# A change to a kernel

A Trainium2 kernel in raw Bass. Each change is traced through the code before it is run; then its result is given, and at the end why.

## The inputs

From the reference program:

~~~python
D_MODEL = 1024
BATCH = 1
SEQ = 512
DEPTH = 2
CHUNK = 64
SB_HEADS = 4
SB_HEAD_DIM = 64
SB_BLOCK = 128
GDN_HEADS = 4
GDN_HEAD_DIM = 128
GDN_CONV = 4
SC_WIDTH = 256
SC_CONV = 3
D_FF = 2816
PLE_DIM = 256
LN_EPS = 1e-5
NORM_EPS = 1e-6
ALPHA = (2 * DEPTH) ** 0.25
BETA = (8 * DEPTH) ** -0.25
SB_WIDTH = SB_HEADS * SB_HEAD_DIM
GDN_WIDTH = GDN_HEADS * GDN_HEAD_DIM
MIX_WIDTH = SB_WIDTH + GDN_WIDTH + SC_WIDTH
OFF_SB = 3 * SB_WIDTH
OFF_GDN_QKV = OFF_SB + 3 * GDN_WIDTH
OFF_GDN_Z = OFF_GDN_QKV + GDN_WIDTH
OFF_GDN_A = OFF_GDN_Z + GDN_HEADS
OFF_GDN_B = OFF_GDN_A + GDN_HEADS
IN_COLS = OFF_GDN_B + 3 * SC_WIDTH
HEAD_DIM = 128
N_MEM_TOK = 256
MEM_HEADS = 4
MEM_W = MEM_HEADS * HEAD_DIM
A_GROUPS = ((128, 1), (512, 4), (2048, 16))
N_A_GROUPS = len(A_GROUPS)
A_HEADS = 8
A_W = A_HEADS * HEAD_DIM
B_Q_HEADS = 8
B_KV_HEADS = 2
B_GROUP = B_Q_HEADS // B_KV_HEADS
B_W = B_Q_HEADS * HEAD_DIM
B_KV_W = B_KV_HEADS * HEAD_DIM
MIX_W = A_W
BRANCH_W = MIX_W + MEM_W
def setup_inputs(seed=0):
    out = dict(first_inputs(seed))
    for name, value in second_inputs(seed + 1).items():
        if name != "x":
            out[name + "_2"] = value
    return out
def setup_inputs(seed=0):
    import zlib
    import numpy as np
    out = dict(_drawn_inputs(seed))
    spreads = {}
    factors = {'gdn_norm_w': 8.0,
     'ple_b_gate': 8.0,
     'norm_g_2': 8.0,
     'mem_norm_g_2': 8.0,
     'mem_qn_g_2': 8.0,
     'mem_kn_g_2': 8.0,
     'qn_a_2': 8.0,
     'kn_a_2': 8.0,
     'qn_b_2': 8.0,
     'kn_b_2': 8.0}
    for name, (base, spread) in spreads.items():
        noise = np.random.default_rng([zlib.crc32(name.encode()), seed]).standard_normal(out[name].shape)
        drawn = base * np.exp(spread * noise) if base else spread * noise
        out[name] = __import__('jax').numpy.asarray(drawn.astype(out[name].dtype))
    for name, factor in factors.items():
        out[name] = (out[name] * factor).astype(out[name].dtype)
    return out
~~~

## The kernel

This version passes the check below. Parts that the changes do not touch are left out, as marked.

~~~python
from collections import namedtuple
from contextlib import ExitStack, contextmanager
import numpy as np
import concourse.bass as bass
from concourse import mybir
P = 128
S = 512
D = 1024
DC = D // P
DEPTH = 2
FF = 2816
FFC = FF // P
# ... lines 13 to 18 left out
RING = 4
UNIT = 1024
MIX_TILES = 28
N_MEM = 256
# ... lines 23 to 50 left out
M_ONES, M_IDENT, M_UPPER, M_SUFFIX, M_DIAG, M_LEVEL = range(6)
# ... lines 52 to 56 left out
class Link:
    def __init__(self, eng, sem):
        self.eng, self.sem, self.n = eng, sem, 0
    def __call__(self, ins):
        ins.then_inc(self.sem, 1)
        self.n = self.n + 1
        self.eng.wait_ge(self.sem, self.n)
# ... lines 64 to 86 left out
def build(nc, T):
    g = Chip()
    with ExitStack() as ctx:
# ... lines 90 to 100 left out
        g.Y, _ = place("Y", (P, DC, S), F32)
        g.XH, _ = place("x_hi", (P, DC, S), F32R)
        g.XL, _ = place("x_lo", (P, DC, S), F32R)
        g.T, _ = place("T", (P, 7, S), F32)
        g.vec, _ = place("vec", (P, N_VEC), F32)
# ... lines 106 to 112 left out
        def over(name, shape, dt, kib):
            t, off = place(name, shape, dt, arena + kib * 1024)
            assert off + int(np.prod(shape[1:])) * (2 if dt == BF16 else 4) <= end, name
            return t
# ... lines 117 to 137 left out
        g.VV = over("v_tok", (P, 3, 4, S), F32, 0)
        g.QR = over("qk", (P, 2, 6, S), F32, 24)
        g.O = over("o", (P, 12, S), F32, 48)
# ... lines 141 to 146 stand in the diff
        g.MEM = over("mem", (P, DC, N_MEM), F32, 48)
        g.MH = over("mem_hi", (P, DC, N_MEM), F32R, 56)
        g.ML = over("mem_lo", (P, DC, N_MEM), F32R, 64)
        g.MK = over("mem_k", (P, 4, N_MEM), F32, 48)
# ... lines 151 to 154 left out
        g.BK = over("b_k", (P, 2, S), F32, 4)
        g.BQ = over("b_q", (P, 8, S), F32, 8)
        g.ps = ctx.enter_context(nc.psum_tensor("ps", [P, 8, S], F32))
# ... lines 158 to 164 stand in the diff
            ab_t gates_in gates_out g_done gcol_mm gcol_done ug_done gb_mm eg_done kd_in kd_out egc_done
            dec_in dec_out kk_mm m_done kt_done kd_done vt_done vb_done c_done xmat_done xcopy_done ymat_done
            e_done qdec_done ks_done r_done vn_mm vn_done o_mm o_copied ds_mm s_done osq_done oss_mm osr_done
            memhi_done memlo_done qraw_done qsq_done qss_mm qrs_done qk_done vcopy_done
            s_mm smax_done p_done pn_done pt_mm ptc_done o_mm2 o_done gate_done silu_g_done gout_done ohi_done olo_done
            rms_done""".split()
        g.s = namedtuple("Semaphores", names)(*(ctx.enter_context(nc.semaphore(n)) for n in names))
        g.raw_landed = [ctx.enter_context(nc.semaphore(f"raw_landed{i}")) for i in range(RING)]
        block = ctx.enter_context(nc.Block())
        block.sync(lambda sp: sync_program(nc, sp, g, T))
# ... lines 175 to 186 left out
    u0, r0 = BASE["AB"][i], R_MEM[i]
# ... lines 188 to 201 left out
    for half in range(2):
# ... lines 203 to 262 left out
ATT_WIDTH = {"mem": N_MEM, "a": 768, "b": S}
# ... lines 264 to 271 left out
SB_START, SB_STEP = 7, 4
# ... lines 273 to 278 left out
def sb_head(v, lag):
    h, rest = divmod(v - SB_START - lag, SB_STEP)
    return h if rest == 0 and 0 <= h < HEADS else None
SB_OFF = (0, 512, 1024, 896)
# ... lines 283 to 302 stand in the diff
        src = w[u, :, :]
        if wait is not None:
            sp.wait_ge(s.lo_ready, wait)
# ... lines 306 to 311 stand in the diff
            sp.wait_ge(s.lo_ready, i * RING + (k - RING + 1))
            sp.dma_start(g.raw[:, k, :], src).then_inc(g.raw_landed[k], 16)
    for u in range(N_UNITS // RING * RING, N_UNITS):
        load(u % RING, u, u - RING + 1)
    for j in range(DC):
        sp.wait_ge(s.y_done, 72 + j + 1)
        sp.dma_start(T["out"][:, j, :], g.Y[:, j, :]).then_inc(s.out_landed, 16)
    sp.wait_ge(s.out_landed, 16 * DC)
def pool_program(nc, pool, g, T):
    s = g.s
    def low(k, ready):
        pool.wait_ge(s.hi_ready, ready)
        pool.tensor_tensor(g.wl[:, k, :], g.raw[:, k, :], g.wh[:, k, :], ALU.subtract).then_inc(s.lo_ready, 1)
    def low_many(u0, u1):
        u = u0
        while u < u1:
            loops = (u1 - u) // RING if u % RING == 0 else 0
            if loops > 1:
                with pool.Fori(u // RING, u // RING + loops) as i:
                    for k in range(RING):
                        low(k, i * RING + (k + 1))
# ... lines 333 to 347 left out
def act_program(nc, act, g, T):
    s, ps, flat = g.s, g.ps, g.flat
    link = Link(act, s.act_link)
    fn = nc.scalar.activation
    eps_ffn, eps_ln, eps_rms, one = (g.small[:, 15, k:k + 1] for k in range(4))
    def vec(name, k, n=1):
        return g.vec[:, VEC[name][0] + k:VEC[name][0] + k + n]
    def log_exp_tables():
        act.preload_act_table_set("natural_log_exp_and_others")
    def hi(u0, i=0):
        k = u0 % RING
        if u0 >= N_UNITS:
            return
        act.wait_ge(g.raw_landed[k], i * 16 + 16 * (u0 // RING + 1))
        if u0 >= RING:
            act.wait_ge(s.unit_done, i * RING + (u0 - RING + 1))
        fn(g.wh[:, k, :], g.raw[:, k, :], ACT.Copy).then_inc(s.hi_ready, 1)
    def hi_many(u0, n):
        loops = n // RING
        if loops > 1:
            with act.Fori(0, loops) as i:
                for k in range(RING):
                    hi(u0 + RING + k, i)
        else:
            loops = 0
        for k in range(loops * RING, n):
# ... lines 374 to 380 stand in the diff
        fn(out, out, ACT.Exp, scale=-0.5).then_inc(sem, 1)
# ... lines 382 to 391 stand in the diff
            act.wait_ge(s.norm_done, 8 * n + j + 1)
            fn(g.Y[:, j, :], g.Y[:, j, :], ACT.Identity, scale=vec("ln_g", 8 * n + j),
               bias=vec("ln_b", 8 * n + j)).then_inc(s.x_done, 1)
            act.wait_ge(s.x_done, 8 * n + j + 1)
            if n < 7:
                fn(g.XH[:, j, :], g.Y[:, j, :], ACT.Copy).then_inc(s.xhi_done, 1)
            else:
                square(X_TURN[0], j, g.Y[:, j, :])
                if j in (2, 4, 6):
                    hi(BASE["A"] + 4 + j // 2)
    def ffn(c, n):
        u0, v0 = BASE[f"in{c}"], BASE[f"out{c}"]
        act.preload_act_table(ACT.Silu)
        with act.Fori(0, FFC // 2) as i:
            for k in range(2):
                act.wait_ge(s.unit_done, i * 4 + (u0 + 2 * k + 1))
                fn(g.T[:, 4 + k, :], ps[:, k, :], ACT.Silu).then_inc(s.silu_done, 1)
                hi(u0 + 2 * k + 4, i)
                act.wait_ge(s.gated_done, i * 2 + (FFC * c + k + 1))
                hi(u0 + 2 * k + 5, i)
        hi_many(v0, FFC // 2)
        hi(v0 + FFC // 2 + 4)
# ... lines 414 to 426 stand in the diff
            if c == 3:
                act.dma_start(g.MEM[:, :, :], T["mem_t"]).then_inc(s.arena_landed, 16)
# ... lines 429 to 431 left out
    def mix_hi(m, k, chunk, src):
        fn(g.XH[:, chunk, :], src, ACT.Copy).then_inc(s.mixhi_done, 1)
    def mixer(m):
        u0 = BASE[f"mix{m}"]
        for v in range(29):
            for t in qk_tiles(v):
                if t >= 3:
                    act.wait_ge(s.qkn_done, 8 * m + t - 2)
                fn(g.T[:, 4 + t % 3, :], g.CV[:, t, :], ACT.Square).then_inc(s.qksq_done, 1)
            hi(u0 + v + 4)
            for t in qk_tiles(v):
                r = g.T[:, 4 + t % 3, :]
                act.wait_ge(s.ss_done, 8 * m + t + 1)
                inv_sqrt(r, ps[:, t % 3, :], 1.0, eps_rms, s.ssr_done)
# ... lines 446 to 460 left out
            if h is not None:
                sp = g.SP[:, h % 2, :]
# ... lines 463 to 467 left out
                fn(sp, sp, ACT.Ln, bias=one).then_inc(s.ln_done, 1)
# ... lines 469 to 472 left out
            if v == SB_START + 3:
# ... lines 474 to 478 left out
                fn(g.small[:, 8, 0:4], vec("a_log", 4 * m, 4), ACT.Exp).then_inc(s.gates_out, 1)
# ... lines 480 to 499 left out
        for e in range(m * (STEPS - NT), (m + 1) * (STEPS - NT)):
# ... lines 501 to 504 left out
            fn(g.XS[:, j % 2, :], ps[:, j % NT, :], ACT.Copy).then_inc(s.xcopy_done, 1)
        log_exp_tables()
        for n in range(NT + 2):
            if n < NT:
# ... lines 509 to 512 left out
                fn(g.VN[:, :], ps[:, 1, :], ACT.Copy).then_inc(s.vn_done, 1)
                act.wait_ge(s.o_mm, 4 * m + n + 1)
                fn(o, ps[:, 2, :].rearrange("p (h q) -> p h q", h=4), ACT.Copy).then_inc(s.o_copied, 1)
                act.wait_ge(s.o_copied, 4 * m + n + 1)
                fn(g.T[:, n, :].rearrange("p (h q) -> p h q", h=4), o, ACT.Square).then_inc(s.osq_done, 1)
            if 1 <= n <= NT:
                act.wait_ge(s.oss_mm, 4 * m + n)
                inv_sqrt(g.T[:, n - 1, :], ps[:, 4, :], 1.0 / P, eps_rms, s.osr_done)
            if n >= 2:
                cols = slice((n - 2) * P, (n - 1) * P)
                act.wait_ge(s.mixsrc_done, 6 * m + 2 + n - 1)
                fn(g.XH[:, 2:6, cols], g.CV[:, 0:4, cols], ACT.Copy).then_inc(s.mixhi_done, 1)
        n, v0 = mixer_norm(m), BASE[f"mixout{m}"]
# ... lines 526 to 546 stand in the diff
                act.wait_ge(s.y_done, 8 * n + j - 1)
            fn(g.T[:, 4 + j % 2, :], ps[:, 4 + j % 4, :], ACT.Sigmoid, bias=vec("ple_b", 8 * l + j))\
                .then_inc(s.sig_done, 1)
# ... lines 550 to 556 stand in the diff
        if r >= 2:
            act.wait_ge(s.qss_mm, r - 1)
        fn(g.T[:, r % 2, 0:width], src, ACT.Square).then_inc(s.qsq_done, 1)
    def qk_rstd(r, width=S):
# ... lines 561 to 563 left out
        inv_sqrt(g.RS[:, r % 2, 0:width], ps[:, 2, 0:width], 1.0 / P, eps_rms, s.qrs_done)
    flat_t = g.T[:, :, :].rearrange("p a b -> p (a b)")
    def group(op):
        e0, n, k = op
        if 1 <= k <= n:
# ... lines 569 to 573 left out
            fn(flat_t[:, 2560:2560 + width], flat[:, 6 * S:6 * S + width], ACT.Copy).then_inc(s.ptc_done, 1)
        if k < n:
# ... lines 576 to 582 left out
            src = buf if kind == "a" else ps[:, 4 + e % 2, 0:width]
            fn(buf, src, ACT.Exp, scale=SCALE, bias=g.small[:, 9, e % 2:e % 2 + 1],
# ... lines 585 to 599 stand in the diff
            for j in range(DC):
                act.wait_ge(s.y_done, 64 + j + 1)
                square(X_TURN[1], j, g.Y[:, j, :])
            for v in range(4):
                hi(u0 + v + 4)
# ... lines 605 to 611 stand in the diff
        for t in range(4, 6):
            hi(u0 + t + 4)
    def attend(i):
# ... lines 615 to 619 left out
        for op in PLANS[i]:
            if not isinstance(op, Unit):
                item(op)
            else:
                for mid in op.mid:
                    item(mid)
                hi(op.u + 4)
                if op.kind == "gate":
# ... lines 628 to 630 left out
                    fn(g.G[:, op.t, :], ps[:, op.t % 2, :], ACT.Copy).then_inc(s.gate_done, 1)
                elif op.r is not None:
                    qk_square(op.r, normed(g, op.r), N_MEM if op.kind == "mem_k" else S)
    def tail(i):
        u0 = BASE["AB"][i] + (U_A, U_B)[i] - 12
        act.preload_act_table(ACT.Silu)
        act.wait_ge(s.gate_done, 12 * i + 12)
        for t in range(13):
# ... lines 639 to 642 left out
            if t >= 1:
                act.wait_ge(s.gout_done, 12 * i + t)
                fn(g.OH[:, t - 1, :], g.O[:, t - 1, :], ACT.Copy).then_inc(s.ohi_done, 1)
            if t >= 6 and t % 2 == 0:
                hi(u0 + t // 2 - 3 + 4)
        if i == 0:
            act.wait_ge(s.olo_done, 12)
            act.dma_start(g.MEM[:, :, :], T["mem_t"]).then_inc(s.arena_landed, 16)
            act.dma_start(g.ROPE[:, :, :], T["rope_b"]).then_inc(s.arena_landed, 16)
        for v in range(4, 12):
            if i == 0 and v == 6:
                act.wait_ge(s.arena_landed, 16 * ARENA_LANDED[1])
                memory_squares(1)
            if i == 0 and v == 8:
# ... lines 657 to 667 stand in the diff
        ffn(2 * l, 4 * l)
        mixer(l)
# ... lines 670 to 675 left out
def dve_program(nc, dve, g, T):
    s, ps, flat = g.s, g.ps, g.flat
    link = Link(dve, s.dve_link)
    v = nc.vector
    ones, ident, upper = g.mat[:, M_ONES, :], g.mat[:, M_IDENT, :], g.mat[:, M_UPPER, :]
    def vec(name, k, n=1):
        return g.vec[:, VEC[name][0] + k:VEC[name][0] + k + n]
# ... lines 683 to 686 left out
    def over_cols(k, n):
        return g.small[:, k, 4 * n:4 * n + 4].unsqueeze(2).broadcast_to([P, 4, P])
# ... lines 689 to 708 stand in the diff
    def norm(n):
        mean, var = g.T[:, 4, :], g.T[:, 6, :]
        def after(j):
            if n < 7:
# ... lines 713 to 729 stand in the diff
    def ffn(c, n):
        u0, v0 = BASE[f"in{c}"], BASE[f"out{c}"]
        with dve.Fori(0, FFC // 2) as i:
            for k in range(2):
# ... lines 734 to 741 left out
                v.tensor_tensor(g.HL[:, j, :].rearrange("p a n -> p (a n)"), g.T[:, 6, :],
                                g.HH[:, j, :].rearrange("p a n -> p (a n)"), ALU.subtract).then_inc(s.hlo_done, 1)
                dve.wait_ge(s.hlo_done, i * 2 + (FFC * c + k + 1))
        for half in range(2):
            for j in range(4 * half, 4 * half + 4):
                dve.wait_ge(s.unit_done, v0 + FFC // 2 + (-(-FFC * (j - 3) // DC) if half else 0))
# ... lines 748 to 756 stand in the diff
        v.tensor_tensor(g.XL[:, chunk, :], src, g.XH[:, chunk, :], ALU.subtract).then_inc(s.mixlo_done, 1)
    def mixer(m):
        u0 = BASE[f"mix{m}"]
        def convolve(t, src):
            def tap(d):
                return vec("conv", 48 * m + 12 * (3 - d) + t)
            link(v.tensor_scalar(g.CV[:, t, :], src, tap(0), None, ALU.mult))
            for d in (1, 2, 3):
                ins = v.scalar_tensor_tensor(out=g.CV[:, t, d:S], in0=src[:, 0:S - d], scalar=tap(d),
                                             in1=g.CV[:, t, d:S], op0=ALU.mult, op1=ALU.add)
# ... lines 767 to 769 left out
        def short_conv(t):
            c, h, b = (g.PR[:, 10 + 3 * t + k, :] for k in range(3))
            def tap(d):
                return vec("sconv", 6 * m + 2 * (2 - d) + t)
# ... lines 774 to 780 left out
        def decays(n):
# ... lines 782 to 784 left out
            v.tensor_tensor(g.small[:, 6, 4 * n:4 * n + 4], heads(ps[:, 0, :])[:, :, P - 1],
                            g.small[:, 5, 4 * n:4 * n + 4], ALU.subtract).then_inc(s.kd_in, 1)
# ... lines 787 to 796 left out
        for w in range(29):
            dve.wait_ge(s.unit_done, u0 + w + 1)
            src = ps[:, mix_bank(w), :]
            if w == 0:
                v.tensor_copy(g.AB[0:8, :], src[0:8, :]).then_inc(s.proj_evac, 1)
            elif V_CONV <= w < V_SC:
                convolve(w - V_CONV, src)
            else:
                k = w - V_SB + 4 if w < V_CONV else w - V_SC + 10 if w < V_Z else w - V_Z
                v.tensor_copy(g.PR[:, k, :], src).then_inc(s.proj_evac, 1)
# ... lines 807 to 824 left out
            if h is not None:
                sp = g.SP[:, h % 2, :]
# ... lines 827 to 835 left out
            if w == SB_START + 4:
                dve.wait_ge(s.gates_out, m + 1)
                ga, sp, gg, beta = (g.small[:, k, :] for k in (0, 2, 3, 4))
# ... lines 839 to 841 left out
                v.tensor_scalar(gg, sp, -1.0, None, ALU.mult).then_inc(s.g_done, 1)
# ... lines 843 to 884 left out
        for j in range(STEPS):
# ... lines 886 to 895 left out
            else:
                bank = 4 + 2 * (k % 2)
# ... lines 898 to 901 left out
                v.tensor_tensor(g.E[:, k, :], g.E[:, k, :], ps[:, bank, :], ALU.subtract).then_inc(s.e_done, 1)
# ... lines 903 to 916 left out
        for n in range(NT):
# ... lines 918 to 923 left out
            else:
                dve.wait_ge(s.ks_done, 3 * m + n)
                link(v.tensor_tensor(heads(g.TM[:, :]), heads(ps[:, 0, :]), over_cols(7, n), ALU.mult))
                v.tensor_tensor(heads(g.RT[:, :]), g.CV[:, 8:12, cols], heads(g.TM[:, :]), ALU.subtract)\
                    .then_inc(s.r_done, 1)
            gated(n)
            if n < NT - 1:
# ... lines 931 to 933 left out
                else:
# ... lines 935 to 937 left out
                    v.tensor_tensor(g.ST[:, :], g.ST[:, :], ps[:, 3, :], ALU.add).then_inc(s.s_done, 1)
                dve.wait_ge(s.s_done, 3 * m + n + 1)
        gated(NT)
        gated(NT + 1)
        n, v0 = mixer_norm(m), BASE[f"mixout{m}"]
        for j in range(DC):
            dve.wait_ge(s.unit_done, v0 + j + 1)
# ... lines 945 to 989 stand in the diff
    def qk_apply(r, x, gain, width=S, rope=None):
        dve.wait_ge(s.qrs_done, r + 1)
        ins = v.scalar_tensor_tensor(out=x, in0=x, scalar=gain, in1=g.RS[:, r % 2, 0:width], op0=ALU.mult,
                                     op1=ALU.mult)
        if rope is not None:
# ... lines 995 to 1004 left out
            ins = v.tensor_tensor(x[0:n, :], x[0:n, :], swap, ALU.add)
# ... lines 1006 to 1012 left out
    def group(op):
        e0, n, k = op
        e = e0 + k
        if k < n:
# ... lines 1017 to 1021 left out
            if kind == "a":
                dve.wait_ge(s.pt_mm, e - 1)
                link(v.tensor_tensor(buf[:, 0:S], flat[:, 4 * S:5 * S], g.MASK[:, c * S:(c + 1) * S], ALU.add))
                link(v.tensor_tensor(buf[:, S:768], flat[:, 5 * S:5 * S + 256], g.MASK[:, 4 * S:4 * S + 256], ALU.add))
# ... lines 1026 to 1034 left out
            v.tensor_scalar(buf, buf, den, None, ALU.mult).then_inc(s.pn_done, 1)
    def memory(i):
        u0, (kb, vb) = BASE["AB"][i], MEM_BANK[i]
# ... lines 1038 to 1044 stand in the diff
        for t in range(2):
            v.tensor_copy(g.MV[:, t, :], ps[:, vb + t, :]).then_inc(s.vcopy_done, 1)
    def norm_tile(r, width):
        x = normed(g, r)
        if r % 56 < 8:
            i = r // 56
            qk_apply(r, x, vec("mem_k" if width == N_MEM else "mem_q", i), width)
        elif r < R_MEM[1]:
            t = (r - R_A) % 6
            qk_apply(r, x, vec("kn_a" if t % 2 else "qn_a", t // 2), rope=32)
        else:
            qk_apply(r, x, vec("kn_b" if r < R_B + 2 else "qn_b", 0), rope=P)
    def attend(i):
# ... lines 1058 to 1063 left out
        for op in PLANS[i]:
            if not isinstance(op, Unit):
                item(op)
            else:
# ... lines 1068 to 1079 left out
                elif op.r is not None:
                    qk_raw(op.r, op.u, normed(g, op.r), op.r % 2, N_MEM if op.kind == "mem_k" else S)
    def tail(i):
        u0 = BASE["AB"][i] + (U_A, U_B)[i] - 12
        for t in range(13):
# ... lines 1085 to 1089 left out
            if t >= 1:
                dve.wait_ge(s.ohi_done, 12 * i + t)
                v.tensor_tensor(g.OL[:, t - 1, :], g.O[:, t - 1, :], g.OH[:, t - 1, :], ALU.subtract)\
# ... lines 1093 to 1098 stand in the diff
                v.tensor_tensor(g.Y[:, j, :], g.Y[:, j, :], ps[:, j, :], ALU.add).then_inc(s.y_done, 1)
    v.memset(g.small[:, 15, 0:1], 4 * LN_EPS).then_inc(s.gated_done, 1)
    v.memset(g.small[:, 15, 1:2], LN_EPS).then_inc(s.consts_done, 1)
# ... lines 1102 to 1104 left out
    dve.wait_ge(s.x_landed, 16)
# ... lines 1106 to 1116 left out
def pe_program(nc, pe, g, T):
    s, ps, flat = g.s, g.ps, g.flat
    mm = nc.tensor.matmul
    ones, ident = g.mat[:, M_ONES, :], g.mat[:, M_IDENT, :]
    def weight(u):
        return g.wh[:, u % RING, :], g.wl[:, u % RING, :]
    def tile(u0, i, out, xh, xl, mid=()):
        wh, wl = weight(u0)
        pe.wait_ge(s.lo_ready, i * RING + (u0 + 1))
        for kc in range(DC):
            if kc == DC // 2:
                for op in mid:
                    item(op)
            c = slice(kc * P, (kc + 1) * P)
            mm(out, wh[:, c], xh[:, kc, :], start=kc == 0, stop=False)
            mm(out, wh[:, c], xl[:, kc, :], start=False, stop=False)
            ins = mm(out, wl[:, c], xh[:, kc, :], start=False, stop=kc == DC - 1)
        ins.then_inc(s.unit_done, 1)
    def first_tiles(q, u0, outs):
        pe.wait_ge(s.lo_ready, u0 + len(outs))
        for kc in range(DC):
            pe.wait_ge(s.xlo_done, 8 * q + kc + 1)
            c = slice(kc * P, (kc + 1) * P)
            for t, out in enumerate(outs):
                wh, wl = weight(u0 + t)
                mm(out, wh[:, c], g.XH[:, kc, :], start=kc == 0, stop=False)
                mm(out, wh[:, c], g.XL[:, kc, :], start=False, stop=False)
                ins = mm(out, wl[:, c], g.XH[:, kc, :], start=False, stop=kc == DC - 1)
                if kc == DC - 1:
                    ins.then_inc(s.unit_done, 1)
    def out_phase(v0, chunks, hi, lo, ready, halves=2):
        per = chunks // 2
        for half in range(halves):
            u0 = v0 + per * half
            def unit(k, i, first, last):
                u = u0 + k
                wh, wl = weight(u)
                pe.wait_ge(s.lo_ready, i * RING + (u + 1))
# ... lines 1155 to 1170 left out
            loops = (per - 2) // RING
            if loops > 1:
                with pe.Fori(0, loops) as i:
                    for k in range(RING):
# ... lines 1175 to 1177 left out
            for k in range(1 + RING * loops, per):
                unit(k, 0, False, k == per - 1)
    def out_tiles(u0):
        for q in range(4 * FFC):
# ... lines 1182 to 1187 left out
            mm(out, wh[:, c], g.HL[:, kc, :], start=False, stop=False)
            ins = mm(out, wl[:, c], g.HH[:, kc, :], start=False, stop=kc == FFC - 1)
# ... lines 1190 to 1205 stand in the diff
            for k in range(2):
                tile(u0 + 2 * k, i, ps[:, k, :], g.XH, g.XL)
                tile(u0 + 2 * k + 1, i, ps[:, 2 + k, :], g.XH, g.XL)
# ... lines 1209 to 1211 left out
        out_phase(v0, FFC, g.HH, g.HL, lambda k, half, i: pe.wait_ge(s.hlo_done, i * 8 + (FFC * c + 2 * k + 2)), 1)
        out_tiles(v0 + FFC // 2)
        stats(n)
    def mixer(m):
        u0 = BASE[f"mix{m}"]
        first_tiles(mixer_norm(m), u0, [ps[:, b, :] for b in range(4)])
        for v in range(4, 29):
            bank = mix_bank(v)
            last = [w for w in range(v) if mix_bank(w) == bank]
            if last:
                pe.wait_ge(s.proj_evac, 29 * m + last[-1] + 1)
            if bank in (4, 5) and v < V_CONV + 3:
                pe.wait_ge(s.sbv_copied, m + 1)
            tile(u0 + v, 0, ps[:, bank, :], g.XH, g.XL)
# ... lines 1226 to 1265 left out
            for t in qk_tiles(v):
# ... lines 1267 to 1271 left out
                mm(ps[:, t % 3, :], ones, g.T[:, 4 + t % 3, :], start=True, stop=True).then_inc(s.ss_done, 1)
# ... lines 1273 to 1277 left out
            if v >= V_DECAY:
# ... lines 1279 to 1286 left out
                mm(ps[:, 0, :], ones, g.T[:, n, :], start=True, stop=True).then_inc(s.gb_mm, 1)
# ... lines 1288 to 1347 left out
        def output_sum(n):
# ... lines 1349 to 1351 left out
            mm(ps[:, 4, :], ones, g.T[:, n, :], start=True, stop=True).then_inc(s.oss_mm, 1)
# ... lines 1353 to 1397 left out
        for j in range(3, DC):
            if j >= 4:
                pe.wait_ge(s.y_done, 8 * n + j - 3)
            tile(v0 + j, 0, ps[:, OUT_BANK[j % 4], :], g.XH, g.XL)
        stats(n)
    def ple(l):
        n, u0 = 4 * l + 3, BASE[f"ple{l}"]
        def projection(half):
            u = u0 + 3 + 2 * half
# ... lines 1407 to 1413 left out
                    ins = mm(ps[:, jj, :], wl[:, c], g.PH[:, kk, :], start=False, stop=kk == 1)
            ins.then_inc(s.unit_done, 1)
# ... lines 1416 to 1428 stand in the diff
    def value_unit(u, v, kks, width, hi, lo, cols, bank, mid=(), freed=None):
        wh, wl = weight(u)
        pe.wait_ge(s.lo_ready, u + 1)
        for kk in range(kks):
# ... lines 1433 to 1438 left out
            for t, c in enumerate(cols):
                if first and freed is not None:
                    pe.wait_ge(s.vcopy_done, freed + t + 1)
                out = ps[:, bank + t, 0:width]
                mm(out, hi[:, kc, c], wh[:, w], start=first, stop=False)
                mm(out, hi[:, kc, c], wl[:, w], start=False, stop=False)
                ins = mm(out, lo[:, kc, c], wh[:, w], start=False, stop=last)
# ... lines 1446 to 1510 left out
    def memory(i):
        u0, (kb, vb) = BASE["AB"][i], MEM_BANK[i]
        def key(t):
            tile(u0 + t, 0, ps[:, kb + t, 0:N_MEM], g.MH, g.ML)
        def value(t):
            value_unit(u0 + 2 + t, t, 2, S, g.MH, g.ML, natural[0:2], vb)
        pe.wait_ge(s.memlo_done, 8 * i + 8)
        if i == 0:
            pe.wait_ge(s.sig_done, 16)
            key(0)
            stats(7)
# ... lines 1522 to 1535 stand in the diff
        if isinstance(op, Group):
            group(op)
        else:
# ... lines 1539 to 1542 left out
            mm(ps[:, 2, 0:width], ones, g.T[:, r % 2, 0:width], start=True, stop=True).then_inc(s.qss_mm, 1)
    def attend(i):
        pe.wait_ge(s.xlo_done, 8 * (8 + i) + 8)
        pe.wait_ge(s.vcopy_done, V_MEM[i] + 2)
        for op in PLANS[i]:
            if not isinstance(op, Unit):
                item(op)
            elif op.kind == "a_v":
                grp, half = op.t % 12 // 4, op.t // 12
                if op.t % 12 == 0:
                    pe.wait_ge(s.qraw_done, R_A + 24 * half)
                    pe.wait_ge(s.qrs_done, R_A + 24 * half)
                value_unit(op.u, op.t % 4, 2, S, g.XH, g.XL, tokens if grp else natural, 0, op.mid,
                           V_A + 12 * half + 4 * (grp - 1) if grp else None)
            elif op.kind == "b_v":
# ... lines 1558 to 1560 left out
                value_unit(op.u, op.t, 4, 256, g.XH, g.XL, natural, 0, op.mid)
            elif op.kind == "gate":
# ... lines 1563 to 1565 left out
                tile(op.u, 0, ps[:, op.t % 2, :], g.XH, g.XL, op.mid)
            else:
# ... lines 1568 to 1571 left out
                if op.kind == "mem_k":
                    tile(op.u, 0, ps[:, op.r % 2, 0:N_MEM], g.MH, g.ML, op.mid)
                else:
                    tile(op.u, 0, ps[:, op.r % 2, :], g.XH, g.XL, op.mid)
    def tail(i):
        u0 = BASE["AB"][i] + (U_A, U_B)[i] - 12
        pe.wait_ge(s.o_done, N_TILES_ATT[i])
        pe.wait_ge(s.gate_done, 12 * i + 12)
# ... lines 1580 to 1586 stand in the diff
        ffn(2 * l, 4 * l)
        mixer(l)
# ... lines 1589 to 1603 left out
def weight_stream(x):
    parts = []
    for l in range(DEPTH):
        for half in range(2):
# ... lines 1608 to 1633 left out
    for half in range(2):
# ... lines 1635 to 1711 left out
    T = {k: nc.dram_tensor("in_" + k, a.shape, mybir.dt.from_np(a.dtype), kind="ExternalInput").ap()
         for k, a in arrays.items()}
# ... lines 1714 to 1717 left out
~~~

## The check

Each version is built for the chip and then run in the instruction-level simulator with its race detector on. The run must end, and the outputs must be finite and agree with the reference within bounds. A version can fail by a data race, a semaphore race, a deadlock, NaN or inf, wrong values, a read of memory that it has not written, or a refusal by the build. The simulator fills memory that was never written with NaN and refuses most reads of bytes that still belong to an earlier tile. The race detector takes semaphore waits and drains, with what follows from them, as order. Queue order serves between TensorE's matmuls and transposes, except in the row-tile case below; on another engine it does not order a compute instruction's write after an earlier compute instruction's read, whatever the distance. It also counts as data races, when nothing orders them, two engines on one PSUM bank and 32-partition quadrant, reads included; two matmuls from different row tiles of one tiling mode into one bank and quadrant; and two Pool instructions in which different Q7 cores both read or both write the same 16 partitions, the cores being counted from each operand's start partition. A wait on an engine's compute instruction covers its earlier compute instructions. Most reads of SBUF or PSUM bytes last written under another tensor's name are refused, padding included.

## Change 1, to the kernel above

~~~diff
--- before.py
+++ after.py
@@ -141,6 +141,7 @@
         g.MASK = over("masks", (P, 2304), BF16, 72)
         g.ROPE = over("rope", (P, 2, S), F32, 77)
         g.RS = over("rstd", (P, 2, S), F32, 81)
+        g.MT = over("mem_tmp", (P, 4, N_MEM), F32, 81)
         g.TR = over("rope_partner", (P, S), F32, 85)
         g.OH = over("o_hi", (P, 12, S), F32R, 0)
         g.OL = over("o_lo", (P, 12, S), F32R, 24)
@@ -158,7 +159,7 @@
         g.flat = g.ps[:, :, :].rearrange("p b n -> p (b n)")
         names = """x_landed const_landed arena_landed hi_ready lo_ready unit_done consts_done
             silu_done gated_done hhi_done hlo_done y_done ysum_done sq_done sqsum_done stat_done var_done
-            std_done norm_done x_done xhi_done xlo_done dve_link act_link out_landed
+            std_done norm_done x_done xhi_done xlo_done mean_sq mem_sq mem_sum mem_stat mem_std mem_rms dve_link act_link out_landed
             ph_done pl_done sig_done proj_evac cvs_done z_done
             sbvt_done sbv_copied z_mm zs_done ln_done sp_done suf_done arg_done att_done sbo_done
             mixsrc_done mixhi_done mixlo_done qksq_done ss_done ssr_done qkn_done
@@ -283,20 +284,16 @@
 SB_LEN = (512, 384, 256, 128)
 def mixer_norm(l):
     return 4 * l + 1
-MEM_TURN, X_TURN = (7, 10), (9, 11)
-MEM_STATS, X_STATS = (15, 19), (18, 20)
+X_TURN = (8, 9)
+SUMS = DC - 1
+X_STATS = (17, 18)
 MEM_BANK = ((6, 4), (0, 2))
 X_BANK = (3, 4)
-def turn(n):
-    return n if n < 7 else 8
-def stats_at(n):
-    return 2 * n + 2 if n < 7 else 17
 def gate_unit(u0, j):
     return u0 + j + (0, 0, 0, 1, 2, 2, 2, 2)[j]
 def sync_program(nc, sp, g, T):
     s = g.s
     w = T["weights"]
-    sp.dma_start(g.Y[:, :, :], T["x_t"]).then_inc(s.x_landed, 16)
     sp.dma_start(g.vec[:, :], T["vecs"]).then_inc(s.const_landed, 16)
     sp.dma_start(g.mat[:, :, :], T["mats"]).then_inc(s.const_landed, 16)
     def load(k, u, wait):
@@ -306,6 +303,8 @@
         sp.dma_start(g.raw[:, k, :], src).then_inc(g.raw_landed[k], 16)
     for u in range(RING):
         load(u, u, None)
+        if u == 0:
+            sp.dma_start(g.Y[:, :, :], T["x_t"]).then_inc(s.x_landed, 16)
     with sp.Fori(1, N_UNITS // RING) as i:
         for k in range(RING):
             src = w[bass.ds(sp.snap(i * RING + k), 1), :, :].rearrange("a p n -> p (a n)")
@@ -374,7 +373,7 @@
             hi(u0 + RING + k)
     def square(n, j, src, width=S):
         if j >= 2:
-            act.wait_ge(s.sqsum_done, 8 * n + j - 1)
+            act.wait_ge(s.sqsum_done, SUMS * n + j - 1)
         fn(g.T[:, 2 + j % 2, 0:width], src, ACT.Square).then_inc(s.sq_done, 1)
     def inv_sqrt(out, src, scale, eps, sem):
         link(fn(out, src, ACT.Ln, scale=scale, bias=eps))
@@ -382,10 +381,12 @@
     def norm(n, eps, squared=0):
         for j in range(squared, DC):
             act.wait_ge(s.y_done, 8 * n + j + 1)
-            square(turn(n), j, g.Y[:, j, :])
+            square(n, j, g.Y[:, j, :])
         log_exp_tables()
         if n == 7:
             hi(BASE["A"] + 4)
+        act.wait_ge(s.stat_done, 2 * n + 1)
+        fn(g.T[:, 0, :], ps[:, 0, :], ACT.Square, scale=1.0 / D).then_inc(s.mean_sq, 1)
         act.wait_ge(s.var_done, n + 1)
         inv_sqrt(g.T[:, 5, :], g.T[:, 6, :], 1.0, eps, s.std_done)
         for j in range(DC):
@@ -414,13 +415,13 @@
         hi(v0 + FFC // 2 + 5)
         for j in range(4):
             act.wait_ge(s.y_done, 8 * n + j + 1)
-            square(turn(n), j, g.Y[:, j, :])
+            square(n, j, g.Y[:, j, :])
         for k in range(2, FFC // 2):
             hi(v0 + FFC // 2 + k + 4)
             if k in (4, 7, 10):
                 j = 4 + (k - 4) // 3
                 act.wait_ge(s.y_done, 8 * n + j + 1)
-                square(turn(n), j, g.Y[:, j, :])
+                square(n, j, g.Y[:, j, :])
         if c % 2:
             act.wait_ge(s.unit_done, v0 + FFC)
             act.dma_start(g.PT_[:, :, :], T["p_t"][:, c // 2, :, :]).then_inc(s.arena_landed, 16)
@@ -526,21 +527,19 @@
         for j in range(DC):
             hi(v0 + j + 4)
             act.wait_ge(s.y_done, 8 * n + j + 1)
-            square(turn(n), j, g.Y[:, j, :])
+            square(n, j, g.Y[:, j, :])
         norm(n, eps_ln, squared=DC)
     def ple(l):
         n, u0 = 4 * l + 3, BASE[f"ple{l}"]
         act.wait_ge(s.arena_landed, (16, 80)[l])
         for k in range(2):
             fn(g.PH[:, k, :], g.PT_[:, k, :], ACT.Copy).then_inc(s.ph_done, 1)
-        if l == 1:
-            memory_squares(0)
         hi(u0 + 4)
-        if l == 1:
-            memory_split(0)
         act.preload_act_table(ACT.Sigmoid)
         for j in range(DC):
             if j == 4:
+                if l == 1:
+                    memory_squares(0)
                 hi(u0 + 9)
             act.wait_ge(s.unit_done, max(gate_unit(u0, j), u0 + 3) + 1)
             if j >= 2:
@@ -550,7 +549,11 @@
             hi(u0 + 5 + j + j // 4)
             if j >= 1:
                 act.wait_ge(s.y_done, 8 * n + j)
-                square(turn(n), j - 1, g.Y[:, j - 1, :])
+                square(n, j - 1, g.Y[:, j - 1, :])
+            if l == 1 and j == 4:
+                log_exp_tables()
+                memory_split(0)
+                act.preload_act_table(ACT.Sigmoid)
         norm(n, eps_ln, squared=DC - 1)
     def qk_square(r, src, width=S):
         act.wait_ge(s.qraw_done, r + 1)
@@ -585,15 +588,15 @@
                accum_out=g.small[:, 10, e % 2:e % 2 + 1]).then_inc(s.p_done, 1)
     def memory_squares(i):
         for j in range(DC):
-            square(MEM_TURN[i], j, g.MEM[:, j, :], N_MEM)
+            if j >= 2:
+                act.wait_ge(s.mem_sum, SUMS * i + j - 1)
+            fn(g.MT[:, 1 + j % 2, :], g.MEM[:, j, :], ACT.Square).then_inc(s.mem_sq, 1)
     def memory_split(i):
-        act.wait_ge(s.stat_done, MEM_STATS[i])
-        bank = (7, 0)[i]
-        inv_sqrt(g.T[:, 5, 0:N_MEM], ps[:, bank, 0:N_MEM], 1.0 / D, eps_rms, s.std_done)
+        act.wait_ge(s.mem_stat, i + 1)
+        inv_sqrt(g.MT[:, 3, :], ps[:, (7, 0)[i], 0:N_MEM], 1.0 / D, eps_rms, s.mem_std)
         for j in range(DC):
-            act.wait_ge(s.rms_done, 16 * i + j + 1)
-            fn(g.MH[:, j, :], g.T[:, 2 + j % 2, 0:N_MEM], ACT.Copy).then_inc(s.memhi_done, 1)
-        act.wait_ge(s.memlo_done, 8 * i + 8)
+            act.wait_ge(s.mem_rms, 8 * i + j + 1)
+            fn(g.MH[:, j, :], g.MT[:, 1 + j % 2, :], ACT.Copy).then_inc(s.memhi_done, 1)
     def memory(i):
         u0 = BASE["AB"][i]
         if i == 1:
@@ -605,7 +608,7 @@
         act.wait_ge(s.stat_done, X_STATS[i])
         inv_sqrt(g.T[:, 5, :], ps[:, X_BANK[i], :], 1.0 / D, eps_rms, s.std_done)
         for j in range(DC):
-            act.wait_ge(s.rms_done, 16 * i + 8 + j + 1)
+            act.wait_ge(s.rms_done, 8 * i + j + 1)
             fn(g.XH[:, j, :], g.T[:, 2 + j % 2, :], ACT.Copy).then_inc(s.xhi_done, 1)
         for t in range(2):
             qk_square(R_MEM[i] + t, g.MK[:, t, :], N_MEM)
@@ -657,11 +660,12 @@
                 log_exp_tables()
                 memory_split(1)
             hi(u0 + v + 4)
-    for k in range(RING):
-        hi(k)
+    hi(0)
     act.wait_ge(s.x_landed, 16)
     for j in range(DC):
         fn(g.XH[:, j, :], g.Y[:, j, :], ACT.Copy).then_inc(s.xhi_done, 1)
+    for k in range(1, RING):
+        hi(k)
     act.wait_ge(s.const_landed, 32)
     act.wait_ge(s.consts_done, 3)
     for l in range(DEPTH):
@@ -689,20 +693,24 @@
     def small4(k):
         return g.small[:, k, :].rearrange("p (n h) -> p n h", h=4)
     def sum_y(q, j):
+        if j == SUMS:
+            return
         dve.wait_ge(s.y_done, 8 * q + j + 1)
         if j == 0:
             v.tensor_copy(g.T[:, 0, :], g.Y[:, j, :]).then_inc(s.ysum_done, 1)
         else:
             v.tensor_tensor(g.T[:, 0, :], g.T[:, 0, :], g.Y[:, j, :], ALU.add).then_inc(s.ysum_done, 1)
-        dve.wait_ge(s.ysum_done, 8 * q + j + 1)
-    def sum_sq(n, j, width=S):
-        acc, sq = g.T[:, 1, 0:width], g.T[:, 2 + j % 2, 0:width]
-        dve.wait_ge(s.sq_done, 8 * n + j + 1)
+        dve.wait_ge(s.ysum_done, SUMS * q + j + 1)
+    def add_up(acc, sq, j, sem, count):
         if j == 0:
-            v.tensor_copy(acc, sq).then_inc(s.sqsum_done, 1)
+            v.tensor_copy(acc, sq).then_inc(sem, 1)
         else:
-            v.tensor_tensor(acc, acc, sq, ALU.add).then_inc(s.sqsum_done, 1)
-        dve.wait_ge(s.sqsum_done, 8 * n + j + 1)
+            v.tensor_tensor(acc, acc, sq, ALU.add).then_inc(sem, 1)
+        dve.wait_ge(sem, count)
+    def sum_sq(n, j):
+        if j < SUMS:
+            dve.wait_ge(s.sq_done, 8 * n + j + 1)
+            add_up(g.T[:, 1, :], g.T[:, 2 + j % 2, :], j, s.sqsum_done, SUMS * n + j + 1)
     def low(q, j):
         dve.wait_ge(s.xhi_done, 8 * q + j + 1)
         v.tensor_tensor(g.XL[:, j, :], g.Y[:, j, :], g.XH[:, j, :], ALU.subtract).then_inc(s.xlo_done, 1)
@@ -713,17 +721,21 @@
                 low(n + 1, j)
             else:
                 sum_sq(X_TURN[0], j)
-        dve.wait_ge(s.stat_done, stats_at(n))
-        link(v.tensor_scalar(mean, ps[:, 0, :], 1.0 / D, None, ALU.mult))
-        link(v.tensor_tensor(g.T[:, 0, :], mean, mean, ALU.mult))
+        dve.wait_ge(s.stat_done, 2 * n + 2)
+        dve.wait_ge(s.mean_sq, n + 1)
         link(v.scalar_tensor_tensor(out=var, in0=ps[:, 1, :], scalar=1.0 / D, in1=g.T[:, 0, :],
                                     op0=ALU.mult, op1=ALU.subtract))
         v.tensor_scalar(var, var, 0.0, None, ALU.max).then_inc(s.var_done, 1)
-        dve.wait_ge(s.std_done, turn(n) + 1)
-        link(v.tensor_tensor(mean, mean, g.T[:, 5, :], ALU.mult))
+        link(v.tensor_scalar(mean, ps[:, 0, :], 1.0 / D, None, ALU.mult))
+        def centre(j):
+            if j < DC:
+                link(v.tensor_tensor(g.Y[:, j, :], g.Y[:, j, :], mean, ALU.subtract))
+        centre(0)
+        centre(1)
+        dve.wait_ge(s.std_done, n + 1)
         for j in range(DC):
-            link(v.tensor_tensor(g.Y[:, j, :], g.Y[:, j, :], g.T[:, 5, :], ALU.mult))
-            v.tensor_tensor(g.Y[:, j, :], g.Y[:, j, :], mean, ALU.subtract).then_inc(s.norm_done, 1)
+            v.tensor_tensor(g.Y[:, j, :], g.Y[:, j, :], g.T[:, 5, :], ALU.mult).then_inc(s.norm_done, 1)
+            centre(j + 2)
             if j >= 1:
                 after(j - 1)
         after(DC - 1)
@@ -748,9 +760,7 @@
                 v.scalar_tensor_tensor(out=g.Y[:, j, :], in0=g.Y[:, j, :], scalar=2 * ALPHA, in1=ps[:, j, :],
                                        op0=ALU.mult, op1=ALU.add).then_inc(s.y_done, 1)
                 sum_y(n, j)
-                if j % 4:
-                    sum_sq(turn(n), j - 1)
-            sum_sq(turn(n), 4 * half + 3)
+                sum_sq(n, j)
         norm(n)
     def mix_low(m, k, chunk, src):
         dve.wait_ge(s.mixhi_done, 8 * m + k + 1)
@@ -945,45 +955,45 @@
             v.scalar_tensor_tensor(out=g.Y[:, j, :], in0=g.Y[:, j, :], scalar=ALPHA, in1=ps[:, OUT_BANK[j % 4], :],
                                    op0=ALU.mult, op1=ALU.add).then_inc(s.y_done, 1)
             sum_y(n, j)
-            if j:
-                sum_sq(turn(n), j - 1)
-        sum_sq(turn(n), DC - 1)
+            sum_sq(n, j)
         norm(n)
     def ple(l):
         n = 4 * l + 3
         for k in range(2):
             dve.wait_ge(s.ph_done, 2 * l + k + 1)
             v.tensor_tensor(g.PL[:, k, :], g.PT_[:, k, :], g.PH[:, k, :], ALU.subtract).then_inc(s.pl_done, 1)
-        if l == 1:
-            memory_norm(0)
         for j in range(DC):
             dve.wait_ge(s.sig_done, 8 * l + j + 1)
             link(v.tensor_tensor(g.T[:, 6, :], g.T[:, 4 + j % 2, :], ps[:, j % 4, :], ALU.mult))
             v.scalar_tensor_tensor(out=g.Y[:, j, :], in0=g.Y[:, j, :], scalar=ALPHA, in1=g.T[:, 6, :],
                                    op0=ALU.mult, op1=ALU.add).then_inc(s.y_done, 1)
             sum_y(n, j)
-            if j:
-                sum_sq(turn(n), j - 1)
-        sum_sq(turn(n), DC - 1)
+            sum_sq(n, j)
+            if l == 1 and j == 3:
+                memory_sums(0)
+            if l == 1 and j == 4:
+                memory_norm(0)
         norm(n)
-    def rms(o, k0, src, gain, hi, lo, sem_hi, sem_lo, width):
-        dve.wait_ge(s.std_done, o + 1)
+    def rms(src, gain, hi, lo, temp, rstd, sem, sem_hi, sem_lo, k0):
+        def rest(j):
+            dve.wait_ge(sem_hi, k0 + j + 1)
+            v.tensor_tensor(lo[:, j, :], temp[j % 2], hi[:, j, :], ALU.subtract).then_inc(sem_lo, 1)
         for j in range(DC):
-            t = g.T[:, 2 + j % 2, 0:width]
             if j >= 2:
                 dve.wait_ge(sem_lo, k0 + j - 1)
-            v.scalar_tensor_tensor(out=t, in0=src[:, j, :], scalar=vec(gain[0], gain[1] + j), in1=g.T[:, 5, 0:width],
-                                   op0=ALU.mult, op1=ALU.mult).then_inc(s.rms_done, 1)
+            v.scalar_tensor_tensor(out=temp[j % 2], in0=src[:, j, :], scalar=vec(gain[0], gain[1] + j), in1=rstd,
+                                   op0=ALU.mult, op1=ALU.mult).then_inc(sem, 1)
             if j >= 1:
-                rest(hi, lo, sem_hi, sem_lo, k0, j - 1, width)
-        rest(hi, lo, sem_hi, sem_lo, k0, DC - 1, width)
+                rest(j - 1)
+        rest(DC - 1)
+    def memory_sums(i):
+        for j in range(SUMS):
+            dve.wait_ge(s.mem_sq, 8 * i + j + 1)
+            add_up(g.MT[:, 0, :], g.MT[:, 1 + j % 2, :], j, s.mem_sum, SUMS * i + j + 1)
     def memory_norm(i):
-        for j in range(DC):
-            sum_sq(MEM_TURN[i], j, N_MEM)
-        rms(MEM_TURN[i], 8 * i, g.MEM[:, :, :], ("mem_g", 8 * i), g.MH, g.ML, s.memhi_done, s.memlo_done, N_MEM)
-    def rest(hi, lo, sem_hi, sem_lo, k0, j, width):
-        dve.wait_ge(sem_hi, k0 + j + 1)
-        v.tensor_tensor(lo[:, j, :], g.T[:, 2 + j % 2, 0:width], hi[:, j, :], ALU.subtract).then_inc(sem_lo, 1)
+        dve.wait_ge(s.mem_std, i + 1)
+        rms(g.MEM, ("mem_g", 8 * i), g.MH, g.ML, [g.MT[:, 1, :], g.MT[:, 2, :]], g.MT[:, 3, :], s.mem_rms,
+            s.memhi_done, s.memlo_done, 8 * i)
     def qk_raw(r, u, out, bank, width=S):
         dve.wait_ge(s.unit_done, u + 1)
         v.tensor_copy(out, ps[:, bank, 0:width]).then_inc(s.qraw_done, 1)
@@ -1038,7 +1048,9 @@
         if i == 1:
             for j in range(DC):
                 sum_sq(X_TURN[1], j)
-        rms(X_TURN[i], 8 * (8 + i), g.Y[:, :, :], ("norm_g", 8 * i), g.XH, g.XL, s.xhi_done, s.xlo_done, S)
+        dve.wait_ge(s.std_done, X_TURN[i] + 1)
+        rms(g.Y, ("norm_g", 8 * i), g.XH, g.XL, [g.T[:, 2, :], g.T[:, 3, :]], g.T[:, 5, :], s.rms_done,
+            s.xhi_done, s.xlo_done, 8 * (8 + i))
         for t in range(2):
             qk_raw(R_MEM[i] + t, u0 + t, g.MK[:, t, :], kb + t, N_MEM)
         dve.wait_ge(s.unit_done, u0 + 6)
@@ -1093,6 +1105,7 @@
                     .then_inc(s.olo_done, 1)
         for half in range(2):
             if i == 0 and half:
+                memory_sums(1)
                 memory_norm(1)
             dve.wait_ge(s.unit_done, u0 + 6 * half + 6)
             for j in range(4 * half, 4 * half + 4):
@@ -1190,16 +1203,33 @@
             if q % DC == DC - 1:
                 ins.then_inc(s.unit_done, 1)
     def stats(n):
-        pe.wait_ge(s.ysum_done, 8 * n + 8)
-        pe.wait_ge(s.sqsum_done, 8 * turn(n) + 8)
-        mm(ps[:, 0, :], ones, g.T[:, 0, :], start=True, stop=True).then_inc(s.stat_done, 1)
-        mm(ps[:, 1, :], ones, g.T[:, 1, :], start=True, stop=True).then_inc(s.stat_done, 1)
-    def rms_stats(o, bank, width):
-        pe.wait_ge(s.sqsum_done, 8 * o + 8)
-        mm(ps[:, bank, 0:width], ones, g.T[:, 1, 0:width], start=True, stop=True).then_inc(s.stat_done, 1)
+        pe.wait_ge(s.ysum_done, SUMS * (n + 1))
+        mm(ps[:, 0, :], ones, g.T[:, 0, :], start=True, stop=False)
+        pe.wait_ge(s.sqsum_done, SUMS * (n + 1))
+        mm(ps[:, 1, :], ones, g.T[:, 1, :], start=True, stop=False)
+        pe.wait_ge(s.y_done, 8 * n + 8)
+        mm(ps[:, 0, :], ones, g.Y[:, SUMS, :], start=False, stop=True).then_inc(s.stat_done, 1)
+        pe.wait_ge(s.sq_done, 8 * n + 8)
+        mm(ps[:, 1, :], ones, g.T[:, 2 + SUMS % 2, :], start=False, stop=True).then_inc(s.stat_done, 1)
+    def rms_stats(i):
+        o, bank = X_TURN[i], X_BANK[i]
+        pe.wait_ge(s.sqsum_done, SUMS * (o + 1))
+        mm(ps[:, bank, :], ones, g.T[:, 1, :], start=True, stop=False)
+        pe.wait_ge(s.sq_done, 8 * o + 8)
+        mm(ps[:, bank, :], ones, g.T[:, 2 + SUMS % 2, :], start=False, stop=True).then_inc(s.stat_done, 1)
+    def memory_stats(i, bank):
+        pe.wait_ge(s.mem_sum, SUMS * (i + 1))
+        pe.wait_ge(s.mem_sq, 8 * i + 8)
+        mm(ps[:, bank, 0:N_MEM], ones, g.MT[:, 0, :], start=True, stop=False)
+        mm(ps[:, bank, 0:N_MEM], ones, g.MT[:, 1 + SUMS % 2, :], start=False, stop=True).then_inc(s.mem_stat, 1)
     def ffn(c, n):
         u0, v0 = BASE[f"in{c}"], BASE[f"out{c}"]
-        first_tiles(n, u0, [ps[:, b, :] for b in (0, 2, 1, 3)])
+        if c:
+            first_tiles(n, u0, [ps[:, b, :] for b in (0, 2, 1, 3)])
+        else:
+            pe.wait_ge(s.xlo_done, 8)
+            for k, b in enumerate((0, 2, 1, 3)):
+                tile(u0 + k, 0, ps[:, b, :], g.XH, g.XL)
         pe.wait_ge(s.silu_done, FFC * c + 2)
         pe.wait_ge(s.gated_done, FFC * c + 2)
         with pe.Fori(1, FFC // 2) as i:
@@ -1416,13 +1446,15 @@
         first_tiles(n, u0, [ps[:, 4 + jj, :] for jj in range(3)])
         pe.wait_ge(s.pl_done, 2 * l + 2)
         projection(0)
-        if l == 1:
-            rms_stats(MEM_TURN[0], 7, N_MEM)
-            pe.wait_ge(s.std_done, MEM_TURN[0] + 1)
         tile(gate_unit(u0, 3), 0, ps[:, 7, :], g.XH, g.XL)
         pe.wait_ge(s.y_done, 8 * n + 4)
         projection(1)
         for j in range(4, 8):
+            if l == 1 and j == 5:
+                pe.wait_ge(s.sig_done, 12)
+                memory_stats(0, 7)
+            if l == 1 and j == 7:
+                pe.wait_ge(s.mem_std, 1)
             tile(gate_unit(u0, j), 0, ps[:, j, :], g.XH, g.XL)
         if l == 0:
             stats(n)
@@ -1522,14 +1554,14 @@
             key(1)
             for t in range(4):
                 value(t)
-            rms_stats(X_TURN[0], X_BANK[0], S)
+            rms_stats(0)
         else:
             pe.wait_ge(s.y_done, 68)
             for t in range(2):
                 key(t)
             for t in range(2):
                 value(t)
-            rms_stats(X_TURN[1], X_BANK[1], S)
+            rms_stats(1)
             for t in range(2, 4):
                 value(t)
     def item(op):
@@ -1580,7 +1612,7 @@
         def ready(k, half, _):
             pe.wait_ge(s.olo_done, 12 * i + 2 * k + 2)
             if i == 0 and half and k == 4:
-                rms_stats(MEM_TURN[1], 0, N_MEM)
+                memory_stats(1, 0)
         out_phase(u0, 12, g.OH, g.OL, ready)
     pe.wait_ge(s.const_landed, 32)
     for l in range(DEPTH):
~~~

### Trace

1. The diff in order.
- `g.MT`: (P,4,256) F32, 4 KiB at arena offset 81, the same bytes as `g.RS`.
- Semaphores `mean_sq mem_sq mem_sum mem_stat mem_std mem_rms` are added.
- `X_TURN=(8,9)`, `SUMS=7`, `X_STATS=(17,18)`; `turn`, `stats_at` and the memory turns are removed.
- Sync: the load of `Y` moves after weight unit 0.
- ACT `square`/`norm`: counts of 7 for `sqsum_done`, and a new Square of bank 0 into `T[0]`.
- ACT `ple`: `memory_squares(0)` moves to j==4 before the sigmoid; `memory_split(0)` moves to the end of j==4.
- ACT `memory_squares`/`memory_split` use `MT` and their own semaphores; `rms_done` is recounted.
- ACT start: `hi(0)`, the x copies, then `hi(1..3)`.
- DVE `sum_y`, `add_up`, `sum_sq`: seven terms. `norm`: subtraction before scaling.
- DVE `ffn`, `mixer`, `ple`: `sum_sq(n, j)` in the same trip as `sum_y(n, j)`. `ple` adds `memory_sums(0)` after j==3 and `memory_norm(0)` after j==4.
- DVE `rms`, `memory`, `tail` are rewritten for the new names.
- PE `stats`, `rms_stats`, `memory_stats`: two matmuls per sum. The first `ffn` uses `tile`. `ple` places the memory statistics at j==5 and a wait at j==7.

2. Start order. Does `hi(0)` before the x copies starve anyone? Sync issues unit 0, then `Y`, then units 1 to 3, with no wait. ACT waits `raw_landed[0]`, then `x_landed` 16, and copies. Pool's `low(0)` needs only `hi_ready` 1. PE's first FFN waits `xlo_done` 8, then `tile` waits `lo_ready` 1, 2, 3, 4, which `hi(0)` and `hi(1..3)` feed. This closes.

3. Counts of `stats`. Per n, `stat_done` rises twice: 2n+1 when the bank 0 group ends, 2n+2 when bank 1 ends. After n=7 it is 16, and `rms_stats(0)` and `rms_stats(1)` give 17 and 18, matching `X_STATS`. `std_done` is n+1 per norm, then 9 and 10 for the X turns, matching `X_TURN[i] + 1`. `sqsum_done` is 7(n+1); `rms_stats(0)` waits 63 and `sq_done` 72. The counts agree.

4. Is the new write of `T[0]` by ACT ordered after PE's read? ACT waits `stat_done` 2n+1, carried by the second bank 0 matmul, which follows the matmul reading `T[0]`. The DVE reads `T[0]` and then bank 0 only after `mean_sq` n+1, so ACT and DVE do not meet on bank 0. PE's remaining matmul at that moment is on bank 1. Closed by ACT's wait for `stat_done` 2n+1 and, for the DVE, by `dve.wait_ge(s.mean_sq, n + 1)`.

5. Does `centre(j)` overwrite a `Y` chunk still being read? Squares 0 to 6 were awaited through `sq_done`. Chunk 7 is read by PE and by ACT's square; PE waits `sq_done` 8n+8 before the last matmul, and the DVE waits `stat_done` 2n+2. Every `centre` is linked, and `T[5]` is read only after `std_done` n+1. Closed.

6. `stats` now starts after sum 6, while the DVE may still read chunk 7's bank. In `ffn` that is bank 7, in `ple` it is `ps[:, j % 4]` = bank 3, both away from banks 0 and 1. In `mixer` it is `OUT_BANK[3]`, whose definition is left out; nothing can be decided there.

7. Is the `T[2]`/`T[3]` ring safe? `square(n, j)` waits 7n+j-1, that is, sum j-2 done. With no mixer work between the two norms and n <= 7, `square(n+1, 1)` rewrites `T[3]`, last read by PE's bank 1 matmul; ACT has waited `var_done` n+1, which follows `stat_done` 2n+2. Closed there.

8. `ple(0)`, n=3, by hand. In trip j the DVE waits `sig_done` j+1, writes y, sums, then `sum_sq(3, j)` waits `sq_done` 24+j+1. ACT emits that square in trip j+1, after the sigmoid of j+1. For trip j+1 with j+1>=2, the sigmoid waits `y_done` 24+j, that is, chunk j-1, already done. Then `act.wait_ge(s.y_done, 8 * n + j)` of that trip is met by chunk j, which the DVE writes before its `sum_sq`. So the DVE's trip j depends on ACT reaching the end of trip j+1, and for l=0 nothing stands in between on that pair. This closes, but the dependence matters for l=1.

9. `ple(1)`, n=7. What does ACT have behind it when trip 4 begins? Trips 1, 2 and 3 issued squares 0, 1 and 2. Seven earlier norms gave 56, so `sq_done` can be 59. The memory squares now raise `mem_sq` and add nothing to `sq_done`.
ACT's trip 4 begins with `if l == 1: memory_squares(0)`. Its j=0 and j=1 write `MT[1]` and `MT[2]`, `mem_sq` 1 and 2. Its j=2 executes `act.wait_ge(s.mem_sum, SUMS * i + j - 1)`, a wait for `mem_sum` >= 1.

10. Who raises `mem_sum`? Only `add_up` inside `memory_sums`. The first call is in DVE `ple` under `if l == 1 and j == 3:`, placed after `sum_sq(n, j)` of the same trip. For j=3 the test `j < SUMS` holds, so the DVE first waits `sq_done` >= 8*7+3+1 = 60.
The 60th increment is `square(n, j - 1, ...)` in ACT's trip 4, after the sigmoid, hence after all of `memory_squares(0)`. ACT waits for `mem_sum` 1, behind the DVE's wait for `sq_done` 60, behind ACT's own later instruction.

11. Could another increment break the cycle? The other `memory_sums` call is in the DVE's `tail(0)`, later on the same queue. Other `sq_done` increments come from `square` in `norm`, `ffn`, `mixer` and `ple`, all either counted in the 56 or later in ACT's program. ACT's queue is strict FIFO by the Trainium skill's TensorE page, as is VectorE's, so neither can pass its wait. The cycle holds on every schedule. The displaced old form did `sum_sq(turn(n), j - 1)` in trip j, which asked only for square 2 in trip 3; the new same-trip call is what reaches for square 3.

12. Remaining places. `memory_stats(0, 7)` at PE j==5 waits `sig_done` 12, ACT's sigmoid of j=3, so bank 7 is free of that read. `MT` against `RS`: each `MT` slice is written by ACT or the DVE before its read, so no read falls on the name `RS`. In `tail(0)`, `memory_sums(1)` follows squares that ACT issues at v==6 with no such detour; the printed lines show no second cycle there.

13. Weighing. The certain fault is the cycle of steps 9 and 10, in the last layer's `ple`, independent of timing. The only earlier possibility is the bank question of step 6, which rests on an unprinted constant. The forecast is that the run stops with ACT on `mem_sum` >= 1 and the DVE on `sq_done` >= 60, the other engines piling up behind them.

Verdict before the run: it deadlocks (chance of passing: 3 in 100).

### Result

The version deadlocked.

~~~text
DeadlockException: Deadlock detected!
simulate(): machine quiescent with 13 timeline(s) still parked — deadlock:
  Core 0: ACT waits for DVE, DVE waits for ACT.
  The program has branches, so an instruction said to be still to come may never run.
  Core 0: ACT is stuck at I-2135 (Activation, kernel.py:593): mem_sum (Sem124) is 0 and must be >= 1. DVE I-6320 (TensorCopy, kernel.py:706) would add 1, but comes 2 instructions after I-6317, where DVE is stuck; 13 more instructions would add to it.
  Core 0: DVE is stuck at I-6317 (TensorTensor, kernel.py:708): sq_done (Sem113) is 59 and must be >= 60. ACT I-2157 (Activation, kernel.py:377) would add 1, but comes 13 instruct
~~~

## Trying a fix

Step 10's cycle: ACT's `mem_sum` 0 against 1, DVE's `sq_done` 59 against 60; the message's end is cut. The same slip follows one trip later: `memory_norm(0)` sits behind `sum_sq(7, 4)`, while ACT's `memory_split(0)` precedes square 4. Both memory calls must precede their trip's `sum_sq`.

~~~diff
--- before.py
+++ after.py
@@ -969,9 +969,9 @@
                                    op0=ALU.mult, op1=ALU.add).then_inc(s.y_done, 1)
             sum_y(n, j)
-            sum_sq(n, j)
             if l == 1 and j == 3:
                 memory_sums(0)
             if l == 1 and j == 4:
                 memory_norm(0)
+            sum_sq(n, j)
         norm(n)
     def rms(src, gain, hi, lo, temp, rstd, sem, sem_hi, sem_lo, k0):
~~~

After `sum_y(7, 3)`, `memory_sums(0)` feeds ACT's seven counts; ACT then reaches square 3. After `sum_y(7, 4)`, `memory_norm(0)` answers `memory_split(0)`, and square 4 follows. PE's `y_done` 60 comes before the detour, so its gates proceed. No count or byte changes. The remaining risks are the unprinted `OUT_BANK`, the overlay of `MT` on earlier arena tensors and the tail, which the deadlock kept from running. Passing looks likely. Chance of passing: 83 in 100.

The patched version passed the check.

The pass confirms that both orders in `ple(1)` close; the patch cures the cycle with no wait added (not run on a chip). The move of `memory_norm(0)` was not tested alone. Sums 3 and 4 now follow the memory work. "Both memory calls must precede" is too strong: ACT's memory calls could follow squares 3 and 4 instead. "ACT's seven counts" is wrong too: ACT waits for `mem_sum` 1 to 6.

## Why change 1 failed

The deciding rule comes from the code: on neither engine may a wait precede the increment that the other engine needs before it can satisfy that wait. In the original kernel, `sum_sq(turn(n), j - 1)` lagged by one trip, and the memory norm came before the loop. A chip would hang too, since the Trainium skill's TensorE page calls the ScalarE and VectorE queues strict FIFO (not run on a chip).

The trace in hindsight. Steps 9 and 10 decided it. The trace stopped at the first cycle: with only that one mended, `sum_sq(7, 4)` would have held DVE before `memory_norm(0)`, as the try reasoned from the code; no run showed it. Step 11's list of where `sq_done` rises is incomplete: `memory` under `if i == 1:` also calls `square(X_TURN[1], j, g.Y[:, j, :])`. That call comes later in ACT's program, so the step's conclusion stands. Step 11 also named what the old one-trip lag had protected. Step 6 rested on the left-out `OUT_BANK`. The patched version keeps the same `stats` and the same chunk 7 read, so in the simulator that doubt is closed; this settles nothing about the chip. The pass likewise shows no deadlock at `tail(0)`'s `memory_sums(1)`, which step 12 had left at the printed lines.

To carry over. When a consumer's wait is moved to an earlier loop trip, or a helper with its own handshake is inserted in two engines' loops, write both programs out at every trip that this touches. Check that neither engine needs, before its part of the handshake, an increment that the other issues only after waiting for that part.
